# A change to a kernel

A Trainium2 kernel in raw Bass. Each change is traced through the code before it is run; then its result is given, and at the end why.

## The inputs

From the reference program:

~~~python
D_MODEL = 1024
BATCH = 1
SEQ = 512
DEPTH = 2
DEC_BATCH = 8
DEC_SEQ = 8
PAST_LEN = 4096
PAGE_SIZE = 128
N_MIXERS = 2
N_A_LAYERS = (DEPTH + 1) // 2
N_B_LAYERS = DEPTH // 2
HEAD_SIZE = 64
RWKV_HEADS = D_MODEL // HEAD_SIZE
DECAY_LORA = 64
AAA_LORA = 64
GATE_LORA = 128
GN_EPS = 6.4e-4
CONV_WIDTH = 31
LN_EPS = 1e-5
N_KEYS = 128
N_EXPERTS = N_KEYS * N_KEYS
PEER_HEADS = 8
PEER_TOPK = 16
PEER_DQ = 256
PEER_DK_HALF = PEER_DQ // 2
PEER_BLOCK = 128
RMS_EPS = 1e-6
kernel_name = "rwkv7_conformerconv_peer_hybrid_step"
_drawn_inputs = setup_inputs
def setup_inputs(seed: int = 0) -> dict:
    key = jax.random.key(seed)
    ks = iter(jax.random.split(key, 64))
    f32 = jnp.float32
    nrm = lambda shape, scale: jax.random.normal(next(ks), shape, f32) * scale
    D, A, Bn = D_MODEL, N_A_LAYERS, N_B_LAYERS
    H, N = RWKV_HEADS, HEAD_SIZE
    return {
        "x_prompt": nrm((BATCH, SEQ, D), 1.0),
        "x_sample": nrm((DEC_BATCH, DEC_SEQ, D), 1.0),
        "state_wkv": nrm((A, DEC_BATCH, H, N, N), 0.5),
        "state_shift": nrm((A, DEC_BATCH, D), 1.0),
        "state_conv": nrm((Bn, DEC_BATCH, CONV_WIDTH - 1, D), 0.5),
        "rwkv_mu": jax.random.uniform(next(ks), (A, 6, D), f32),
        "rwkv_w_rkv": nrm((A, 3, D, D), D ** -0.5),
        "rwkv_w0": nrm((A, D), 0.5) - 1.0,
        "rwkv_w1": nrm((A, D, DECAY_LORA), D ** -0.5),
        "rwkv_w2": nrm((A, DECAY_LORA, D), 0.5 * DECAY_LORA ** -0.5),
        "rwkv_a0": nrm((A, D), 0.1),
        "rwkv_a1": nrm((A, D, AAA_LORA), D ** -0.5),
        "rwkv_a2": nrm((A, AAA_LORA, D), 0.5 * AAA_LORA ** -0.5),
        "rwkv_g1": nrm((A, D, GATE_LORA), D ** -0.5),
        "rwkv_g2": nrm((A, GATE_LORA, D), GATE_LORA ** -0.5),
        "rwkv_k_k": 0.85 + nrm((A, D), 0.05),
        "rwkv_k_a": 1.0 + nrm((A, D), 0.05),
        "rwkv_r_k": nrm((A, H, N), 0.1),
        "rwkv_ln_w": 1.0 + nrm((A, D), 0.05),
        "rwkv_ln_b": nrm((A, D), 0.01),
        "rwkv_w_o": nrm((A, D, D), D ** -0.5),
        "conv_w_pw1": nrm((Bn, D, 2 * D), D ** -0.5),
        "conv_b_pw1": nrm((Bn, 2 * D), 0.01),
        "conv_w_dw": nrm((Bn, CONV_WIDTH, D), CONV_WIDTH ** -0.5),
        "conv_b_dw": nrm((Bn, D), 0.01),
        "conv_ln_g": 1.0 + nrm((Bn, D), 0.05),
        "conv_ln_b": nrm((Bn, D), 0.01),
        "conv_w_pw2": nrm((Bn, D, D), D ** -0.5),
        "conv_b_pw2": nrm((Bn, D), 0.01),
        "norm_mix": 1.0 + nrm((DEPTH, D), 0.05),
        "norm_ffn": 1.0 + nrm((DEPTH, D), 0.05),
        "peer_w_q": nrm((DEPTH, D, PEER_HEADS * PEER_DQ), D ** -0.5),
        "peer_sub_keys": nrm((DEPTH, PEER_HEADS, 2, N_KEYS, PEER_DK_HALF), PEER_DK_HALF ** -0.5),
        "peer_u": nrm((DEPTH, N_EXPERTS, D), D ** -0.5),
        "peer_v": nrm((DEPTH, N_EXPERTS, D), PEER_HEADS ** -0.5),
        "norm_final": 1.0 + nrm((D,), 0.05),
    }
def setup_inputs(seed=0):
    import zlib
    import numpy as np
    out = dict(_drawn_inputs(seed))
    spreads = {}
    factors = {'rwkv_ln_b': 2.774,
     'conv_b_pw1': 4.516,
     'conv_b_dw': 3.308,
     'conv_ln_b': 4.989,
     'conv_b_pw2': 3.636}
    for name, (base, spread) in spreads.items():
        noise = np.random.default_rng([zlib.crc32(name.encode()), seed]).standard_normal(out[name].shape)
        drawn = base * np.exp(spread * noise) if base else spread * noise
        out[name] = __import__('jax').numpy.asarray(drawn.astype(out[name].dtype))
    for name, factor in factors.items():
        out[name] = (out[name] * factor).astype(out[name].dtype)
    return out
~~~

## The kernel

This version passes the check below. Parts that the changes do not touch are left out, as marked.

~~~python
import concourse.bass as bass
from concourse import mybir
from contextlib import ExitStack
import numpy as np
F32 = mybir.dt.float32
U32 = mybir.dt.uint32
ALU = mybir.AluOpType
ACT = mybir.ActivationFunctionType
AX = mybir.AxisListType
P = 128
D = 1024
C = D // P
T = 512
SB, ST = 8, 8
NS = SB * ST
N = T + NS
HALF = N // 2
NB = T // P
HD = 64
# ... lines 20 to 31 left out
class Steps:
    def __init__(self, sem, names, start=0, a_pass_ahead=False):
        self.sem, self.names, self.next = sem, list(names), 0
        self.start = len(self.names) if a_pass_ahead else start
    def value(self, name, i=0):
        return i * len(self.names) + (self.start + self.names.index(name) + 1)
    def all_before(self, i):
        return i * len(self.names) + self.start
    def before(self, name, i):
        assert self.start == len(self.names)
        return i * len(self.names) + (self.names.index(name) + 1)
    def begin(self, engine):
        assert self.start and self.next == 0
        engine.sem_inc(self.sem, self.start)
    def at(self, name):
        assert self.names[self.next] == name, (name, self.names[self.next])
        self.next = (self.next + 1) % len(self.names)
        return self.sem
class Region:
    def __init__(self, tensor, at=0):
        self.tensor, self.at = tensor, at
    def cut(self, *shape, parts=P, dtype=F32):
        n = int(np.prod(shape))
        view = self.tensor[0:parts, self.at:self.at + n]
        self.at += n
        assert self.at <= self.tensor.shape[1], (self.at, self.tensor.shape)
        if dtype != F32:
            view = view.bitcast(dtype)
        if len(shape) == 2:
            view = view.rearrange("p (a b) -> p a b", b=shape[1])
        if len(shape) == 3:
            view = view.rearrange("p (a b c) -> p a b c", b=shape[1], c=shape[2])
        return view
def halves(view):
    return view.rearrange("p (a b) -> p a b", b=HALF)
def of_banks(psum, bank, parts=slice(0, P)):
# ... lines 68 to 70 left out
def rmsnorm(nc, K, gain, out, store=None, ahead=()):
    n = K.name()
    x_in, constants = K.x_in, K.constants
    act_s = Steps(K.sem(f"{n}_act"), [f"square{c}" for c in range(C)] + ["root"])
    pe_s = Steps(K.sem(f"{n}_pe"), [f"summed{c}" for c in range(C)])
    dve_s = Steps(K.sem(f"{n}_dve"), [f"scaled{c}" for c in range(C)])
# ... lines 77 to 79 left out
    with nc.Block() as block:
        @block.scalar
        def _(act):
# ... lines 83 to 89 left out
            act.activation(halves(root), of_banks(K.ps, 0), ACT.Sqrt,
                                      bias=K.eps[:, 0:1], scale=1.0 / D).then_inc(act_s.at("root"), 1)
# ... lines 92 to 120 left out
    K.x_in, K.constants, K.level_in = [K.sem(f"x_in{j}") for j in range(C // 2)], K.sem("constants_loaded"), K.sem("level_in")
# ... lines 122 to 132 left out
def wkv(nc, K, I, normed, low_in, xm, y_out, hid_wa, hid_g, R, xm_at, wo_done, x_back, low2, prm, low_loaded, prm_loaded, wl):
    f = lambda: R.cut(N)
    r_s, k_s, sg, sq, kk, cum, lprev, kf = f(), f(), f(), f(), f(), f(), f(), f()
    av, v_s, nrm = f(), f(), f()
    dead_at = R.at
    e_pos, e_neg, e_prev, factors = f(), f(), f(), R.cut(4, N)
    at, rt, bt, kt = (factors[:, j, :] for j in range(4))
    ba, rk = lprev, sq
    ln = R.cut(2, 2)
    sc, esc = R.cut(3 * NB + SB), K.esc
    tmp_at = R.at
    ptok = R.cut(3, NB, P)
# ... lines 145 to 147 left out
    XT, XTd = R.cut(2, NB, P), R.cut(2, NB, HD)
    g_at = R.at
    G, RB, RK = (R.cut(2, NB, P) for _ in range(3))
    state = R.cut(P)
# ... lines 152 to 155 left out
    assert Q0.at <= dead_at + 3 * N
    Q3 = Region(K.x.rearrange("p c n -> p (c n)"))
    in_turn = lambda pair, last: [pair[i % 2] for i in range(C - 1)] + [last]
    Z = Region(K.arena, xm_at)
# ... lines 160 to 169 stand in the diff
    low_mu = M.cut(C, P)
    assert M.at <= l_at + 4 * NB * HD and K.low_at >= g_at
    low, shift, new_shift = K.low, K.shift, K.new_shift
    xx = K.x
    rows_ready, shift_stored = K.sem("mix_rows_ready"), K.sem("mix_stored")
    mix_dve = Steps(K.sem("mix_dve"), ["steps"] + [f"{x}{k}" for x in ("key", "receptance", "value", "gate") for k in range(C)])
# ... lines 176 to 182 stand in the diff
            for x in steps:
                n = i + x.startswith("+") - x.startswith("-")
                if 0 <= n < C:
                    names.append(f"{x.lstrip('+-')}.{n}")
        return names + [f"{x[1:]}.{C - 1}" for x in steps if x.startswith("-")]
    pe_s = Steps(K.sem("wkv_pe"), passes("wa0 wa1 n1 n0 g",
                 ["bonus"] + [f"gram_{x}{e}" for x in ("L", "LT", "G", "RB", "RK") for e in range(2)]
                 + [x for l in range(1, LEVELS) for x in (f"y{l}_0", f"y{l}_1",
                                                         {1: "tok_v", 2: "tok_b", 3: "tok_k", LEVELS - 1: "+k0"}.get(l),
                                                         f"dXT{l}_0", f"dXT{l}_1") if x]
                 + "R0 +wa0 +wa1 U0 Y0 S0 R1 +k1 U1 Y1 S1 +r0 R2 U2 Y2 S2 +r1 +n1 +n0 R3 U3 +v0 Y3 S3 mean +v1 +g var".split()))
    act_s = Steps(K.sem("wkv_act"), passes("k0 k1 w0 a0 w1 a1 r0 r1 n1 n0 exps v0 v1 g",
                  ["gram_L0", "gram_L1"]
# ... lines 196 to 202 stand in the diff
                  + [f"XT{l}_{e}" for l in (LEVELS - 2, LEVELS - 1) for e in range(2)]
                  + "state0 +logs state1 +kf state2 state3 +kk +rk yc +factors".split()))
    pool_s = Steps(K.sem("wkv_pool"), passes("", ["s_factors", "s_copies"]
                   + [f"co{l}_{e}" for l in range(1, LEVELS - 1) for e in range(2)] + ["XT_sides"]))
    assert NB == 4 and SLEVELS == 3
    ps = K.ps
    Y_AT, D_AT = P, 2 * P
    lev = lambda l, t: K.level[:, 2 * l + t, :]
    of_head = lambda e: slice(HD * e, HD * e + HD)
    of_half = lambda h: slice(h * HALF, (h + 1) * HALF)
    of_prompt = lambda h: slice(h * T // 2, (h + 1) * T // 2)
    K_BANK, R_BANK, N_BANK, V_BANK, WA_BANK = (2, 3), (2, 3), (5, 4), (6, 7), ((4, 5), (6, 7))
    in_two = lambda view: view.rearrange("p (a b) -> p a b", a=2)
    block_half = lambda b, j: slice(b * P + j * HD, b * P + (j + 1) * HD)
    by_block = lambda view: view.rearrange("p (b f) -> p b f", b=NB)
    def later(view, l):
        if len(view.shape) == 3:
            return view.rearrange("p e (g two r) -> p e g two r", two=2, r=2 ** l)[:, :, :, 1, :]
        return view.rearrange("p (g two r) -> p g two r", two=2, r=2 ** l)[:, :, 1, :]
    def packed(view, l):
        if len(view.shape) == 3:
            return view.rearrange("p e (g r) -> p e g r", r=2 ** l)
        return view.rearrange("p (g r) -> p g r", r=2 ** l)
# ... lines 226 to 232 stand in the diff
            yield
        dve.drain()
        tt(y, y, sd[i][:, at], ALU.mult)
        yield
        dve.drain()
        dve.tensor_scalar(y, y, ln[:, i % 2, 0:1], ln[:, i % 2, 1:2], ALU.mult, ALU.add)
        yield
        dve.drain()
        tt(y, y, bon[i][:, at], ALU.add)
        yield
        dve.drain()
# ... lines 244 to 250 stand in the diff
        yield
    with nc.Block() as block:
        @block.sync
        def _(sp):
            weight = (1, 0, 2)
            sp.wait_ge(rows_ready, 1)
            sp.dma_start(I["o_shift"], new_shift).then_inc(shift_stored, 16)
            for i in range(C):
                if i < C - 1:
                    for j, name in enumerate(("k1", "r1", "v1")):
# ... lines 261 to 264 left out
                        sp.dma_start(K.w[j], I["w_rkv"][3 * (i + 1) + weight[j]]).then_inc(wl[j], 16)
                    sp.wait_ge(act_s.sem, act_s.value(f"k1.{i}"))
                    sp.wait_ge(dve_s.sem, dve_s.value(f"rk.{i}"))
                    sp.dma_start(prm, I["cpar"][i + 1]).then_inc(prm_loaded, 16)
                    sp.wait_ge(pe_s.sem, pe_s.value(f"g.{i}"))
                    sp.dma_start(low2, I["low2"][i + 1]).then_inc(low_loaded, 16)
                else:
# ... lines 272 to 285 stand in the diff
        def _(pe):
            def project(n, src, j, h, name, bank):
                for k in range(C):
                    last = pe.matmul(ps[:, bank, 0:HALF], K.w[j][:, k, :], src[:, k, of_half(h)], start=k == 0, stop=k == C - 1)
# ... lines 290 to 292 left out
            def norm_sums(n, h):
                pe.matmul(ps[:, N_BANK[h] if n else 2 + h, 0:HALF], K.headones, sq[:, of_half(h)], start=True, stop=True).then_inc(pe_s.at(f"n{h}.{n}"), 1)
# ... lines 295 to 309 left out
                        pe.wait_ge(mix_dve.sem, mix_dve.value("steps"))
# ... lines 311 to 339 left out
            def front(n):
# ... lines 341 to 359 left out
            def gate_terms(n):
                pe.wait_ge(act_s.sem, act_s.value(f"n0.{n}"))
                for h in range(2):
                    last = pe.matmul(ps[:, 4 + h, 0:HALF], low2[:, 1, :], hid_g[:, of_half(h)], start=True, stop=True)
                last.then_inc(pe_s.at(f"g.{n}"), 1)
# ... lines 365 to 373 left out
            def tokens(i, name, src, bank):
                for b in range(NB):
                    last = pe.transpose(ps[:, bank, b * P:(b + 1) * P], src[:, b * P:(b + 1) * P], K.ident)
# ... lines 377 to 386 stand in the diff
                        yield
            first_front()
            gate_terms(0)
            for i in range(C):
                ahead = front(i + 1) if i < C - 1 else output_so_far()
                def fill(count):
                    for _ in range(count):
                        next(ahead, None)
                pe.wait_ge(act_s.sem, act_s.value(f"v1.{i}"))
                pe.wait_ge(dve_s.sem, dve_s.value(f"rk.{i}"))
# ... lines 397 to 403 left out
                bank = {("G", 0): 0, ("G", 1): 1, ("RB", 0): 2, ("RB", 1): 6, ("RK", 0): 3, ("RK", 1): 7}
# ... lines 405 to 418 left out
                for l in range(1, LEVELS):
# ... lines 420 to 442 left out
                    if l == 1:
                        pe.wait_ge(dve_s.sem, dve_s.value(f"gramRB1.{i}"))
                        tokens(i, "tok_v", v_s, 6)
                    if l == 2:
                        pe.wait_ge(dve_s.sem, dve_s.value(f"gramRK1.{i}"))
                        tokens(i, "tok_b", bt, 7)
# ... lines 449 to 456 stand in the diff
                            for e in range(2):
                                for j in range(1 if corner else 2):
                                    q, width = of_head(j ^ e), HD if corner else HD // 2
                                    last = pe.matmul(ps[of_head(j), 4 * g + e, D_AT + b * width:D_AT + (b + 1) * width],
# ... lines 461 to 471 stand in the diff
                    last.then_inc(pe_s.at(f"R{b}.{i}"), 1)
                def rows_U(b):
                    pe.wait_ge(act_s.sem, act_s.value(f"R{b}.{i}"))
                    if b == 0:
# ... lines 476 to 493 stand in the diff
                pe.wait_ge(dve_s.sem, dve_s.value(f"XT{LEVELS - 1}_1.{i}"))
                rows_R(0)
                fill(3)
                rows_U(0)
                fill(3)
                rows_Y_S(0)
                fill(2)
                rows_R(1)
                fill(3)
# ... lines 503 to 541 stand in the diff
                act.wait_ge(pe_s.sem, pe_s.value(f"wa{h}.{n}"))
                w_bank, a_bank = WA_BANK[h] if n else (2, 3)
                act.activation(sg[:, of_half(h)], ps[:, w_bank, 0:HALF], ACT.Sigmoid, bias=prm[:, W0:W0 + 1]).then_inc(act_s.at(f"w{h}.{n}"), 1)
                act.activation(av[:, of_half(h)], ps[:, a_bank, 0:HALF], ACT.Sigmoid, bias=prm[:, A0:A0 + 1]).then_inc(act_s.at(f"a{h}.{n}"), 1)
# ... lines 546 to 562 left out
            def value(n, h):
                if n:
                    act.wait_ge(pe_s.sem, pe_s.value(f"v{h}.{n}"))
                    act.wait_ge(pool_s.sem, pool_s.value(f"s_copies.{n - 1}"))
                else:
                    act.wait_ge(mix_pe.sem, mix_pe.value("value"))
                act.activation(v_s[:, of_half(h)], ps[:, V_BANK[h] if n else h, 0:HALF], ACT.Copy).then_inc(act_s.at(f"v{h}.{n}"), 1)
# ... lines 570 to 579 left out
            for k in range(C):
                for j in range(2):
                    last = act.activation(low_mu[:, k, of_head(j)], low[:, k, of_head(j)], ACT.Copy,
                                          scale=K.par[:, MU0 + 3 + j, k:k + 1])
# ... lines 584 to 605 left out
            def gate_terms(n):
                act.wait_ge(pe_s.sem, pe_s.value(f"g.{n}"))
# ... lines 608 to 614 stand in the diff
                for e, bank in enumerate((6, 7)):
                    act.wait_ge(pe_s.sem, pe_s.value(f"gram_L{e}.{i}"))
                    act.activation(L[:, e], by_block(ps[:, bank, 0:NB * HD]), ACT.Copy)
                    act.activation(L_low[HD:P, e], by_block(ps[HD:P, bank, NB * HD:2 * NB * HD]), ACT.Copy).then_inc(act_s.at(f"gram_L{e}.{i}"), 1)
                for l in range(1, LEVELS):
                    for g in range(2):
# ... lines 621 to 636 stand in the diff
                rows_R(0)
                if more:
# ... lines 639 to 646 stand in the diff
                        exps(n, part)
# ... lines 648 to 655 stand in the diff
                    key_norm(n, 0)
                rows_R(3)
# ... lines 658 to 677 stand in the diff
        def _(dve):
            tt, ts, stt = dve.tensor_tensor, dve.tensor_scalar, dve.scalar_tensor_tensor
            def neighbours():
                dve.wait_ge(low_in, 32)
                hs, xs = (v[:, :, T:N].rearrange("p c (b t) -> p c b t", t=ST) for v in (normed, xx))
# ... lines 683 to 687 left out
                last.then_inc(mix_dve.at("steps"), 1)
# ... lines 689 to 691 left out
            def logs(n):
# ... lines 693 to 719 left out
            def unit_key(n):
                dve.drain()
                stt(out=kk, in0=k_s, scalar=prm[:, K_K:K_K + 1], in1=nrm, op0=ALU.mult, op1=ALU.mult).then_inc(dve_s.at(f"kk.{n}"), 1)
            def bonus_terms(n):
                dve.wait_ge(act_s.sem, act_s.value(f"r1.{n}"))
                stt(out=rk, in0=r_s, scalar=prm[:, R_K:R_K + 1], in1=kf, op0=ALU.mult, op1=ALU.mult).then_inc(dve_s.at(f"rk.{n}"), 1)
            def key_factors(n):
                dve.wait_ge(act_s.sem, act_s.value(f"exps.{n}"))
                if n:
                    dve.wait_ge(pool_s.sem, pool_s.value(f"s_copies.{n - 1}"))
                tt(ba, kk, av, ALU.mult)
                tt(kt, kf, e_neg, ALU.mult)
                dve.drain()
# ... lines 733 to 740 stand in the diff
            for k in range(C):
                mix(1, xm[1][:, k, :], k).then_inc(mix_dve.at(f"key{k}"), 1)
# ... lines 743 to 761 left out
            for i in range(C):
                n, more = i + 1, i < C - 1
                behind = last_norm(i - 1) if i else iter(())
# ... lines 765 to 767 left out
                for e in range(2):
                    dve.wait_ge(pe_s.sem, pe_s.value(f"gram_LT{e}.{i}"))
                    tt(XTd[:, e], by_block(ps[:, 4 + e, 0:NB * HD]), unsq(lev(0, 1), 1, NB), ALU.mult).then_inc(dve_s.at(f"maskLT{e}.{i}"), 1)
                dve.drain()
                for e in range(2):
                    tt(XTd[:, e], XTd[:, e], unsq(K.ident2, 1, NB), ALU.add).then_inc(dve_s.at(f"level0_{e}.{i}"), 1)
                banks = {("G", 0): 0, ("G", 1): 1, ("RB", 0): 2, ("RB", 1): 6, ("RK", 0): 3, ("RK", 1): 7}
                for name, dst, mask in (("G", G, K.m_before), ("RB", RB, K.m_upto), ("RK", RK, K.m_upto)):
                    for e in range(2):
                        dve.wait_ge(pe_s.sem, pe_s.value(f"gram_{name}{e}.{i}"))
                        tt(dst[:, e], by_block(ps[:, banks[name, e], :]), unsq(mask, 1, NB), ALU.mult).then_inc(dve_s.at(f"gram{name}{e}.{i}"), 1)
# ... lines 779 to 784 stand in the diff
                        if l < LEVELS - 1:
                            rows = later(XTd[:, :, 2 * g:2 * g + 2].rearrange("p e b f -> p e (b f)"), l)
                            tt(rows, rows, packed(ps[:, 4 * g:4 * g + 2, D_AT:D_AT + HD], l), ALU.add).then_inc(dve_s.at(f"XT{l}_{g}.{i}"), 1)
                        else:
# ... lines 789 to 811 stand in the diff
                if more:
# ... lines 813 to 816 left out
                if more:
# ... lines 818 to 820 left out
                    bonus_terms(n)
# ... lines 822 to 834 stand in the diff
            pool.wait_ge(K.level_in, 16)
            for i in range(C):
                pool.wait_ge(dve_s.sem, dve_s.value(f"factors.{i}"))
# ... lines 838 to 841 left out
                else:
                    pool.wait_ge(pool_s.sem, pool_s.value(f"XT_sides.{i - 1}"))
# ... lines 844 to 853 left out
                pool.tensor_copy(K.keep[:, i, 5, :], bon[i][:, T:N]).then_inc(pool_s.at(f"s_copies.{i}"), 1)
                for l in range(1, LEVELS - 1):
                    for g in range(2):
# ... lines 857 to 860 left out
                        pool.tensor_tensor(co[l % 2][g], L[:, :, 2 * g:2 * g + 2], unsq(unsq(lev(l, 0), 1, 2), 1, 2),
                                           ALU.mult).then_inc(pool_s.at(f"co{l}_{g}.{i}"), 1)
                pool.wait_ge(dve_s.sem, dve_s.value(f"XT{LEVELS - 2}_1.{i}"))
# ... lines 864 to 870 stand in the diff
    def until(self, row):
        while self.now < row:
            yield
def retrieval_and_conv(nc, K, I, wo_done, wo_part, x_back, last_norm_of_half):
# ... lines 875 to 877 left out
    UNITS, WIDTH, FROM = ((0, 1), (2, 3, 4)), (256, 320), (0, 256)
# ... lines 879 to 888 left out
    R = Region(K.arena)
# ... lines 890 to 913 left out
    root, inv, mean = (R.cut(WIDTH[1]) for _ in range(3))
# ... lines 915 to 994 left out
    ps = K.ps
    BANK = (5, 6)
    def cols(half):
        return slice(FROM[half], FROM[half] + WIDTH[half])
# ... lines 999 to 1021 left out
    with nc.Block() as block:
# ... lines 1023 to 1443 left out
        def _(act):
# ... lines 1445 to 1575 left out
            def conv(n, half, t):
# ... lines 1577 to 1603 left out
                for c in range(C):
                    yield from tick.until(t["ln"] + 14 + c // 2)
                    act.wait_ge(dve_b.sem, dve_b.value(f"{n}.scaled{c}"))
                    act.activation(cv[half][:, c, :], cv[half][:, c, :], ACT.Silu, bias=K.par[:, CLN_B, c:c + 1],
                                   scale=K.par[:, CLN_G, c:c + 1]).then_inc(act_b.at(f"{n}.silu{c}"), 1)
# ... lines 1609 to 1667 left out
        def _(dve):
            tt, ts, stt = dve.tensor_tensor, dve.tensor_scalar, dve.scalar_tensor_tensor
# ... lines 1670 to 1751 left out
            def linear(n, half, at, bias=None):
                for c in range(C):
# ... lines 1754 to 1758 left out
                    add = 0.0 if bias is None else K.par[:, bias, c:c + 1]
# ... lines 1760 to 1935 left out
            def beside(p):
# ... lines 1937 to 1950 left out
                yield from norm(f"m1{x}", half, t["norm"], NMIX1)
# ... lines 1952 to 1958 stand in the diff
                two = slice(2 * j, 2 * j + 2)
                tt(wo_sum[:, two, :], wo_sum[:, two, :], K.x[:, two, cols(0)], ALU.add)
            dve.drain()
# ... lines 1962 to 1968 stand in the diff
            for _ in last_norm_of_half(dve):
                pass
# ... lines 1971 to 2009 left out
        self.eps = sb("eps", [P, 3])
        self.bias_cols = sb("bias_cols", [P, 2])
        self.arena = sb("arena", [P, ARENA])
        keep = Region(self.arena, KEEP_AT)
        self.keep = keep.cut(C, KEPT * NS).rearrange("p c (k t) -> p c k t", t=NS)
        self.esc = keep.cut(C, 3 * NB + SB)
        self.ps = ctx.enter_context(nc.psum_tensor("psum", [P, 8, 512], F32))[:, :, :]
        cut = Region(self.cst)
        self.ident, self.ones, self.headones = cut.cut(P), cut.cut(P), cut.cut(P)
# ... lines 2019 to 2025 left out
    def sem(self, name):
        return self.ctx.enter_context(self.nc.semaphore(name))
# ... lines 2028 to 2034 left out
def build(nc, I):
    with ExitStack() as ctx:
        K = Kernel(nc, ctx)
# ... lines 2038 to 2040 left out
        K.small = K.arena[:, ARENA - 4 * N:ARENA]
        load_constants(nc, K, I)
        wo_done, x_back = K.sem("w_o_done"), [K.sem(f"x_back{j}") for j in range(2)]
        R = Region(K.arena, work)
        low2, prm = R.cut(2, P), R.cut(NPAR)
        low2_loaded, prm_loaded, wl = K.sem("wkv_low_loaded"), K.sem("wkv_prm_loaded"), [K.sem(f"wkv_w{j}") for j in range(3)]
        first = [(low2, I["low2"][0], low2_loaded), (prm, I["cpar"][0], prm_loaded)]
# ... lines 2048 to 2051 left out
        K.low_at = ARENA - 4 * N - C * (2 * P + 2 * SB + 1)
        X = Region(K.arena, K.low_at)
        K.low, K.shift, K.new_shift = X.cut(C, 2 * P), X.cut(C, SB), X.cut(C, 1 + SB)
        low_loaded = K.sem("low1_loaded")
        rmsnorm(nc, K, NMIX0, h, ahead=[(K.low, I["low1"], low_loaded), (K.shift, I["shift"], low_loaded)] + first)
        Y = Region(K.arena, 0)
        wo_part, last_norm_of_half = wkv(nc, K, I, h, low_loaded, xm, [Y.cut(C, T // 2), Y.cut(C, N - T // 2)], hid_wa, hid_g, R, xm_at, wo_done, x_back, low2, prm, low2_loaded, prm_loaded, wl)
# ... lines 2059 to 2078 left out
def kernel(**inputs):
# ... lines 2080 to 2124 left out
    I = {k: nc.dram_tensor(f"in_{k}", v.shape, F32, kind="ExternalInput").ap() for k, v in arrays.items()}
    I |= {k: nc.dram_tensor(f"out_{k}", s, F32, kind="ExternalOutput").ap() for k, s in outs.items()}
# ... lines 2127 to 2139 left out
~~~

## The check

Each version is built for the chip and then run in the instruction-level simulator with its race detector on. The run must end, and the outputs must be finite and agree with the reference within bounds. A version can fail by a data race, a semaphore race, a deadlock, NaN or inf, wrong values, a read of memory that it has not written, or a refusal by the build. The simulator fills memory that was never written with NaN and refuses most reads of bytes that still belong to an earlier tile.

## Change 1, to the kernel above

~~~diff
--- before.py
+++ after.py
@@ -160,10 +160,9 @@
     wo, wo_part = Z.cut(C * C, P), Z.cut(C, T // 2)
     g_s = in_turn([Q3.cut(N) for _ in range(2)], Z.cut(N))
     bon = in_turn([Q3.cut(N) for _ in range(2)], Z.cut(N))
-    y_s = Q3.cut(T)
-    sc_state, s_tmp = [Q3.cut(P) for _ in range(2)], Q3.cut(P)
-    r_tok, u_tok = Q3.cut(P), Q3.cut(P)
-    yc, ysq = ([one] * (C - 1) + [Z.cut(T)] for one in (Q3.cut(T), Q3.cut(T)))
+    but_last = lambda *shape: [Q3.cut(*shape)] * (C - 1) + [Z.cut(*shape)]
+    y_s, sc_state, s_tmp, r_tok, u_tok = but_last(T), but_last(2, P), but_last(P), but_last(P), but_last(P)
+    yc, ysq = but_last(T), but_last(T)
     sd = ysq
     assert Z.at <= xm_at + 3 * C * N
     M = Region(K.arena, tmp_at)
@@ -176,7 +175,12 @@
     mix_pe = Steps(K.sem("mix_pe"), ["hidden", "key", "receptance", "value", "gate"])
     mix_act = Steps(K.sem("mix_act"), ["scaled", "rate", "gate"])
     p_stored, zeroed = (K.sem(f"wkv_{x}") for x in ("p_stored", "zeroed"))
+    pe_first, act_first, dve_first = (K.sem(f"wkv_{x}_first") for x in ("pe", "act", "dve"))
+    y_before = K.sem("wkv_y_before")
+    WO_BANK = (2, 3, 7, 6)
     wo_loaded, wo_summed, wo_kept, y_half = (K.sem(x) for x in ("w_o_loaded", "w_o_summed", "w_o_kept", "y_half"))
+    def without(name, front, steps):
+        return [x for x in passes(front, steps) if x != name]
     def passes(front, steps):
         names = [f"{x}.0" for x in front.split()]
         for i in range(C):
@@ -196,7 +200,7 @@
                   + [x for l in range(1, LEVELS) for x in (f"y{l}_0", f"y{l}_1",
                                                           {1: "tok_v", 2: "tok_b", 3: "tok_k"}.get(l)) if x]
                   + "+k0 R0 +w0 +a0 +w1 +a1 U0 R1 U1 +k1 +exps +r0 R2 U2 +r1 +n1 +n0 R3 U3 +v0 Y +v1 ysq +g sd".split()))
-    dve_s = Steps(K.sem("wkv_dve"), passes("logs kf kk rk factors",
+    dve_s = Steps(K.sem("wkv_dve"), without(f"y.{C - 2}", "logs kf kk rk factors",
                   ["bonus"] + [f"{x}{e}" for x in ("maskLT", "level0_") for e in range(2)]
                   + [f"gram{x}{e}" for x in ("G", "RB", "RK") for e in range(2)]
                   + [f"XT{l}_{e}" for l in range(1, LEVELS - 2) for e in range(2)] + ["-y"]
@@ -226,7 +230,10 @@
     def norm_of_half(dve, i, at):
         tt, n = dve.tensor_tensor, (at.stop - at.start) // 4
         y = yc[i][:, at]
-        dve.wait_ge(act_s.sem, act_s.value(f"sd.{i}"))
+        if at.stop < T:
+            dve.wait_ge(act_first, 3)
+        else:
+            dve.wait_ge(act_s.sem, act_s.value(f"sd.{i}"))
         for k in range(4):
             quarter = sd[i][:, at.start + k * n:at.start + (k + 1) * n]
             dve.reciprocal(quarter, quarter)
@@ -244,7 +251,9 @@
         for h in range(2):
             if at.start <= h * T // 2 < at.stop:
                 last = tt(y_out[h][:, i, 0:T // 2], yc[i][:, of_prompt(h)], g_s[i][:, of_prompt(h)], ALU.mult)
-        if at.stop == T:
+        if i == C - 2:
+            last.then_inc(y_before, 1)
+        elif at.stop == T:
             last.then_inc(dve_s.at(f"y.{i}"), 1)
         else:
             last.then_inc(y_half, 1)
@@ -272,14 +281,14 @@
                     sp.wait_ge(pe_s.sem, pe_s.value(f"v1.{i}"))
                     for c in range(C):
                         sp.dma_start(wo[:, c * C:(c + 1) * C, :], I["w_o"][c]).then_inc(wo_loaded, 16)
+                    sp.wait_ge(y_before, 1)
+                    sp.wait_ge(pool_s.sem, pool_s.value(f"s_copies.{C - 1}"))
+                    for j, t in enumerate((slice(0, T // 2), slice(T // 2, N))):
+                        sp.dma_start(K.x[:, :, t], I["x"][:, :, t]).then_inc(x_back[j], 16)
                 sp.wait_ge(dve_s.sem, dve_s.value(f"state{NB - 1}.{i}"))
                 for e in range(2):
                     q = of_head(e)
                     sp.dma_start(I["o_wkv_p"][i, q], state[q, q]).then_inc(p_stored, 16)
-            sp.wait_ge(dve_s.sem, dve_s.value(f"yc.{C - 1}"))
-            sp.wait_ge(pool_s.sem, pool_s.value(f"s_copies.{C - 1}"))
-            for j, t in enumerate((slice(0, T // 2), slice(T // 2, N))):
-                sp.dma_start(K.x[:, :, t], I["x"][:, :, t]).then_inc(x_back[j], 16)
             sp.wait_ge(shift_stored, 16)
             sp.wait_ge(p_stored, C * 32)
         @block.tensor
@@ -377,10 +386,14 @@
                 last.then_inc(pe_s.at(f"{name}.{i}"), 1)
             def output_so_far():
                 pe.wait_ge(wo_loaded, 16 * C)
-                pe.wait_ge(dve_s.sem, dve_s.value(f"y.{C - 2}"))
+                pe.wait_ge(y_before, 1)
                 for c in range(C):
+                    if c == 4:
+                        pe.wait_ge(act_s.sem, act_s.value(f"tok_b.{C - 1}"))
+                    if c == 6:
+                        pe.wait_ge(act_s.sem, act_s.value(f"tok_k.{C - 1}"))
                     for k in range(C - 1):
-                        last = pe.matmul(ps[:, 4 + c // 2, of_prompt(c % 2)], wo[:, c * C + k, :], y_out[0][:, k, :],
+                        last = pe.matmul(ps[:, WO_BANK[c // 2], of_prompt(c % 2)], wo[:, c * C + k, :], y_out[0][:, k, :],
                                          start=k == 0, stop=k == C - 2)
                         if k == C - 2 and c % 2:
                             last.then_inc(wo_summed, 1)
@@ -449,8 +462,7 @@
                     if l == 3:
                         pe.wait_ge(act_s.sem, act_s.value(f"tok_v.{i}"))
                         tokens(i, "tok_k", kt, 6)
-                    if i < C - 1:
-                        fill((0, 0, 1, 1, 2, 2, 2)[l])
+                    fill((0, 0, 1, 1, 2, 2, 2)[l] if i < C - 1 else 4 if l > 2 else 0)
                     for g in range(2):
                         pe.wait_ge(act_s.sem, act_s.value(f"y{l}_{g}.{i}"))
                         for b in range(2):
@@ -461,11 +473,13 @@
                                                      XY[g][q, e, b * HD:(b + 1) * HD],
                                                      XY[g][q, 1 - e if corner else e, Y_AT + b * width:Y_AT + (b + 1) * width], start=True, stop=True)
                         last.then_inc(pe_s.at(f"dXT{l}_{g}.{i}"), 1)
+                    if i == C - 1:
+                        fill(4 if l > 2 else 0)
                 def rows_R(b):
                     t = slice(b * P, (b + 1) * P)
                     if b:
                         pe.wait_ge(dve_s.sem, dve_s.value(f"state{b - 1}.{i}"))
-                    pe.matmul(ps[:, 0, 0:P], at[:, t], sc_state[b % 2], start=True, stop=False)
+                    pe.matmul(ps[:, 0, 0:P], at[:, t], sc_state[i][:, b % 2, :], start=True, stop=False)
                     for e in range(2):
                         q = of_head(e)
                         last = pe.matmul(ps[:, 0, q], G[:, e, b, :], ptok[:, 2, b, q], start=False, stop=e == 1)
@@ -476,18 +490,18 @@
                         pe.wait_ge(pool_s.sem, pool_s.value(f"XT_sides.{i}"))
                     for e in range(2):
                         q = of_head(e)
-                        last = pe.matmul(ps[:, 0, P + HD * e:P + HD * e + HD], XT[:, e, b, :], r_tok[:, q], start=True, stop=True)
+                        last = pe.matmul(ps[:, 0, P + HD * e:P + HD * e + HD], XT[:, e, b, :], r_tok[i][:, q], start=True, stop=True)
                     last.then_inc(pe_s.at(f"U{b}.{i}"), 1)
                 def rows_Y_S(b):
                     t = slice(b * P, (b + 1) * P)
-                    pe.matmul(ps[:, 1, t], sc_state[b % 2], rt[:, t], start=True, stop=False)
+                    pe.matmul(ps[:, 1, t], sc_state[i][:, b % 2, :], rt[:, t], start=True, stop=False)
                     pe.wait_ge(act_s.sem, act_s.value(f"U{b}.{i}"))
                     for e in range(2):
-                        pe.matmul(ps[of_head(e), 1, t], u_tok[:, of_head(e)], RB[:, e, b, :], start=False, stop=False)
+                        pe.matmul(ps[of_head(e), 1, t], u_tok[i][:, of_head(e)], RB[:, e, b, :], start=False, stop=False)
                     for e in range(2):
                         last = pe.matmul(ps[of_head(e), 1, t], ptok[:, 2, b, of_head(e)], RK[:, e, b, :], start=False, stop=True)
                     last.then_inc(pe_s.at(f"Y{b}.{i}"), 1)
-                    pe.matmul(ps[:, 0, 2 * P:3 * P], ptok[:, 0, b, :], u_tok, start=True, stop=False)
+                    pe.matmul(ps[:, 0, 2 * P:3 * P], ptok[:, 0, b, :], u_tok[i], start=True, stop=False)
                     last = pe.matmul(ps[:, 0, 2 * P:3 * P], ptok[:, 1, b, :], ptok[:, 2, b, :], start=False, stop=True)
                     last.then_inc(pe_s.at(f"S{b}.{i}"), 1)
                 pe.wait_ge(act_s.sem, act_s.value(f"tok_k.{i}"))
@@ -503,39 +517,65 @@
                 rows_U(1)
                 fill(3)
                 rows_Y_S(1)
-                fill(4)
-                rows_R(2)
-                fill(3)
-                rows_U(2)
-                fill(3)
-                rows_Y_S(2)
-                fill(4)
-                rows_R(3)
-                fill(4)
-                rows_U(3)
-                fill(4)
-                rows_Y_S(3)
-                fill(4)
-                pe.wait_ge(act_s.sem, act_s.value(f"Y.{i}"))
-                pe.wait_ge(dve_s.sem, dve_s.value(f"state{NB - 1}.{i}"))
-                for h in range(2):
-                    last = pe.matmul(ps[:, h, 0:T // 2], K.headones, y_s[:, of_prompt(h)], start=True, stop=True)
-                last.then_inc(pe_s.at(f"mean.{i}"), 1)
-                for _ in ahead:
-                    pass
                 if i < C - 1:
-                    gate_terms(i + 1)
-                pe.wait_ge(act_s.sem, act_s.value(f"ysq.{i}"))
-                for h in range(2):
-                    last = pe.matmul(ps[:, h, 0:T // 2], K.headones, ysq[i][:, of_prompt(h)], start=True, stop=True)
-                last.then_inc(pe_s.at(f"var.{i}"), 1)
+                    fill(4)
+                    rows_R(2)
+                    fill(3)
+                    rows_U(2)
+                    fill(3)
+                    rows_Y_S(2)
+                    fill(4)
+                    rows_R(3)
+                    fill(4)
+                    rows_U(3)
+                    fill(4)
+                    rows_Y_S(3)
+                    fill(4)
+                    pe.wait_ge(act_s.sem, act_s.value(f"Y.{i}"))
+                    pe.wait_ge(dve_s.sem, dve_s.value(f"state{NB - 1}.{i}"))
+                    for h in range(2):
+                        last = pe.matmul(ps[:, h, 0:T // 2], K.headones, y_s[i][:, of_prompt(h)], start=True, stop=True)
+                    last.then_inc(pe_s.at(f"mean.{i}"), 1)
+                    for _ in ahead:
+                        pass
+                    if i < C - 1:
+                        gate_terms(i + 1)
+                    pe.wait_ge(act_s.sem, act_s.value(f"ysq.{i}"))
+                    for h in range(2):
+                        last = pe.matmul(ps[:, h, 0:T // 2], K.headones, ysq[i][:, of_prompt(h)], start=True, stop=True)
+                    last.then_inc(pe_s.at(f"var.{i}"), 1)
+            first, second = of_prompt(0), of_prompt(1)
+            def output_rest(some):
+                for c in some:
+                    if c % 2 == 0:
+                        pe.wait_ge(wo_kept, c // 2 + 1)
+                    last = pe.matmul(ps[:, WO_BANK[c // 2], of_prompt(c % 2)], wo[:, c * C + C - 1, :], y_out[0][:, C - 1, :],
+                                     start=True, stop=True)
+                    if c % 2:
+                        last.then_inc(wo_done, 1)
+            fill(2)
+            pe.wait_ge(act_first, 1)
+            pe.matmul(ps[:, 4, first], K.headones, y_s[i][:, first], start=True, stop=True).then_inc(pe_first, 1)
+            rows_R(2)
+            fill(2)
+            pe.wait_ge(act_first, 2)
+            pe.matmul(ps[:, 4, first], K.headones, ysq[i][:, first], start=True, stop=True).then_inc(pe_first, 1)
+            rows_U(2)
+            fill(3)
+            rows_Y_S(2)
+            fill(2)
+            rows_R(3)
+            for _ in ahead:
+                pass
+            rows_U(3)
+            rows_Y_S(3)
             pe.wait_ge(y_half, 1)
-            for c in range(C):
-                if c % 2 == 0:
-                    pe.wait_ge(wo_kept, c // 2 + 1)
-                last = pe.matmul(ps[:, 4 + c // 2, of_prompt(c % 2)], wo[:, c * C + C - 1, :], y_out[0][:, C - 1, :], start=True, stop=True)
-                if c % 2:
-                    last.then_inc(wo_done, 1)
+            output_rest(range(0, 4))
+            pe.wait_ge(act_s.sem, act_s.value(f"Y.{i}"))
+            pe.matmul(ps[:, 5, first], K.headones, y_s[i][:, second], start=True, stop=True).then_inc(pe_s.at(f"mean.{i}"), 1)
+            output_rest(range(4, C))
+            pe.wait_ge(act_s.sem, act_s.value(f"ysq.{i}"))
+            pe.matmul(ps[:, 5, first], K.headones, ysq[i][:, second], start=True, stop=True).then_inc(pe_s.at(f"var.{i}"), 1)
         @block.scalar
         def _(act):
             def decay_and_rate(n, h):
@@ -608,7 +648,7 @@
                 act.activation(halves(g_s[n]), of_banks(ps, 4), ACT.Copy).then_inc(act_s.at(f"g.{n}"), 1)
             def keep_sums(j):
                 act.wait_ge(wo_summed, j + 1)
-                act.activation(wo_part[:, 2 * j:2 * j + 2, :], in_two(ps[:, 4 + j, :]), ACT.Copy).then_inc(wo_kept, 1)
+                act.activation(wo_part[:, 2 * j:2 * j + 2, :], in_two(ps[:, WO_BANK[j], :]), ACT.Copy).then_inc(wo_kept, 1)
             gate_terms(0)
             for i in range(C):
                 n, more = i + 1, i < C - 1
@@ -621,16 +661,18 @@
                         act.wait_ge(pe_s.sem, pe_s.value(f"y{l}_{g}.{i}"))
                         f = slice(0, P + HD if l < LEVELS - 1 else 2 * P)
                         act.activation(XY[g][:, :, f], ps[:, 4 * g:4 * g + 2, f], ACT.Copy).then_inc(act_s.at(f"y{l}_{g}.{i}"), 1)
+                    if l == 5 and not more:
+                        keep_sums(0)
                     if l <= 3:
                         j, bank, name = ((2, 6, "tok_v"), (0, 7, "tok_b"), (1, 6, "tok_k"))[l - 1]
                         act.wait_ge(pe_s.sem, pe_s.value(f"{name}.{i}"))
                         act.activation(ptok[:, j], by_block(ps[:, bank, :]), ACT.Copy).then_inc(act_s.at(f"{name}.{i}"), 1)
                 def rows_R(b):
                     act.wait_ge(pe_s.sem, pe_s.value(f"R{b}.{i}"))
-                    act.activation(r_tok, ps[:, 0, 0:P], ACT.Copy).then_inc(act_s.at(f"R{b}.{i}"), 1)
+                    act.activation(r_tok[i], ps[:, 0, 0:P], ACT.Copy).then_inc(act_s.at(f"R{b}.{i}"), 1)
                 def rows_U(b):
                     act.wait_ge(pe_s.sem, pe_s.value(f"U{b}.{i}"))
-                    act.activation(u_tok, ps[:, 0, P:2 * P], ACT.Copy).then_inc(act_s.at(f"U{b}.{i}"), 1)
+                    act.activation(u_tok[i], ps[:, 0, P:2 * P], ACT.Copy).then_inc(act_s.at(f"U{b}.{i}"), 1)
                 if more:
                     act.wait_ge(prm_loaded, n * 16 + 16)
                     key(n, 0)
@@ -639,8 +681,31 @@
                     decay_and_rate(n, 0)
                     decay_and_rate(n, 1)
                 rows_U(0)
+                if not more:
+                    keep_sums(1)
                 rows_R(1)
                 rows_U(1)
+                if not more:
+                    first, second = of_prompt(0), of_prompt(1)
+                    act.wait_ge(pe_s.sem, pe_s.value(f"Y1.{i}"))
+                    act.activation(y_s[i][:, first], ps[:, 1, first], ACT.Copy).then_inc(act_first, 1)
+                    rows_R(2)
+                    act.wait_ge(dve_first, 1)
+                    act.activation(ysq[i][:, first], yc[i][:, first], ACT.Square).then_inc(act_first, 1)
+                    rows_U(2)
+                    act.wait_ge(pe_first, 2)
+                    act.activation(sd[i][:, first], ps[:, 4, first], ACT.Sqrt, bias=K.eps[:, 1:2], scale=1.0 / HD).then_inc(act_first, 1)
+                    keep_sums(2)
+                    rows_R(3)
+                    rows_U(3)
+                    keep_sums(3)
+                    act.wait_ge(pe_s.sem, pe_s.value(f"Y3.{i}"))
+                    act.activation(y_s[i][:, second], ps[:, 1, second], ACT.Copy).then_inc(act_s.at(f"Y.{i}"), 1)
+                    act.wait_ge(dve_s.sem, dve_s.value(f"yc.{i}"))
+                    act.activation(ysq[i][:, second], yc[i][:, second], ACT.Square).then_inc(act_s.at(f"ysq.{i}"), 1)
+                    act.wait_ge(pe_s.sem, pe_s.value(f"var.{i}"))
+                    act.activation(sd[i][:, second], ps[:, 5, first], ACT.Sqrt, bias=K.eps[:, 1:2], scale=1.0 / HD).then_inc(act_s.at(f"sd.{i}"), 1)
+                    break
                 if more:
                     key(n, 1)
                     for part in range(3):
@@ -648,8 +713,6 @@
                     receptance(n, 0)
                 rows_R(2)
                 rows_U(2)
-                if not more:
-                    keep_sums(0)
                 if more:
                     receptance(n, 1)
                     key_norm(n, 1)
@@ -658,20 +721,14 @@
                 rows_U(3)
                 if more:
                     value(n, 0)
-                else:
-                    keep_sums(1)
                 act.wait_ge(pe_s.sem, pe_s.value(f"Y{NB - 1}.{i}"))
-                act.activation(y_s, ps[:, 1, :], ACT.Copy).then_inc(act_s.at(f"Y.{i}"), 1)
+                act.activation(y_s[i], ps[:, 1, :], ACT.Copy).then_inc(act_s.at(f"Y.{i}"), 1)
                 if more:
                     value(n, 1)
-                else:
-                    keep_sums(2)
                 act.wait_ge(dve_s.sem, dve_s.value(f"yc.{i}"))
                 act.activation(ysq[i], yc[i], ACT.Square).then_inc(act_s.at(f"ysq.{i}"), 1)
                 if more:
                     gate_terms(n)
-                else:
-                    keep_sums(3)
                 act.wait_ge(pe_s.sem, pe_s.value(f"var.{i}"))
                 act.activation(in_two(sd[i]), ps[:, 0:2, 0:T // 2], ACT.Sqrt, bias=K.eps[:, 1:2], scale=1.0 / HD).then_inc(act_s.at(f"sd.{i}"), 1)
         @block.vector
@@ -733,8 +790,7 @@
                 tt(bt, ba, e_neg, ALU.mult)
             def make_factors(n):
                 stt(out=at, in0=kk, scalar=-1.0, in1=e_prev, op0=ALU.mult, op1=ALU.mult)
-                tt(rt, r_s, e_pos, ALU.mult)
-                dve.memset(sc_state[0], 0.0).then_inc(dve_s.at(f"factors.{n}"), 1)
+                tt(rt, r_s, e_pos, ALU.mult).then_inc(dve_s.at(f"factors.{n}"), 1)
             def last_norm(i):
                 yield from norm_of_half(dve, i, slice(0, T))
             neighbours()
@@ -779,6 +835,7 @@
                 if i:
                     dve.wait_ge(p_stored, i * 32)
                 dve.memset(state, 0.0)
+                dve.memset(sc_state[i][:, 0, :], 0.0)
                 for l in range(1, LEVELS):
                     for g in range(2):
                         dve.wait_ge(pe_s.sem, pe_s.value(f"dXT{l}_{g}.{i}"))
@@ -789,23 +846,25 @@
                             dve.tensor_copy(XT[0:HD, :, 2 * g:2 * g + 2, HD:P], ps[0:HD, 4 * g:4 * g + 2, D_AT:D_AT + P].rearrange(
                                 "p e (b f) -> p e b f", b=2)).then_inc(dve_s.at(f"XT{l}_{g}.{i}"), 1)
                     if l < LEVELS - 1:
-                        next(behind, None)
-                        next(behind, None)
+                        for _ in range(2 if more else 4):
+                            next(behind, None)
                 def update_state(b):
                     dve.wait_ge(pe_s.sem, pe_s.value(f"S{b}.{i}"))
-                    stt(out=s_tmp, in0=ps[:, 0, 2 * P:3 * P], scalar=esc[:, i, 2 * NB + b:2 * NB + b + 1], in1=K.headones,
+                    stt(out=s_tmp[i], in0=ps[:, 0, 2 * P:3 * P], scalar=esc[:, i, 2 * NB + b:2 * NB + b + 1], in1=K.headones,
                         op0=ALU.mult, op1=ALU.mult)
                     dve.drain()
-                    last = stt(out=state, in0=state, scalar=esc[:, i, NB + b:NB + b + 1], in1=s_tmp,
+                    last = stt(out=state, in0=state, scalar=esc[:, i, NB + b:NB + b + 1], in1=s_tmp[i],
                                op0=ALU.mult, op1=ALU.add)
                     if b < NB - 1:
                         dve.drain()
-                        last = ts(sc_state[(b + 1) % 2], state, esc[:, i, b + 1:b + 2], None, ALU.mult)
+                        last = ts(sc_state[i][:, (b + 1) % 2, :], state, esc[:, i, b + 1:b + 2], None, ALU.mult)
                     last.then_inc(dve_s.at(f"state{b}.{i}"), 1)
                 update_state(0)
                 if more:
                     logs(n)
                 update_state(1)
+                if not more:
+                    break
                 if more:
                     rated_key(n)
                 update_state(2)
@@ -822,13 +881,24 @@
                     dve.drain()
                     key_factors(n)
                 dve.wait_ge(pe_s.sem, pe_s.value(f"mean.{i}"))
-                stt(out=in_two(yc[i]), in0=ps[:, 0:2, 0:T // 2], scalar=-1.0 / HD, in1=in_two(y_s),
+                stt(out=in_two(yc[i]), in0=ps[:, 0:2, 0:T // 2], scalar=-1.0 / HD, in1=in_two(y_s[i]),
                     op0=ALU.mult, op1=ALU.add).then_inc(dve_s.at(f"yc.{i}"), 1)
                 if more:
                     make_factors(n)
             dve.drain()
-            for _ in norm_of_half(dve, C - 1, of_prompt(0)):
+            def centred(bank, t):
+                return stt(out=yc[i][:, t], in0=ps[:, bank, of_prompt(0)], scalar=-1.0 / HD, in1=y_s[i][:, t], op0=ALU.mult, op1=ALU.add)
+            dve.wait_ge(pe_first, 1)
+            centred(4, of_prompt(0)).then_inc(dve_first, 1)
+            first_norm = norm_of_half(dve, i, of_prompt(0))
+            for _ in range(4):
+                next(first_norm)
+            update_state(2)
+            for _ in first_norm:
                 pass
+            update_state(3)
+            dve.wait_ge(pe_s.sem, pe_s.value(f"mean.{i}"))
+            centred(5, of_prompt(1)).then_inc(dve_s.at(f"yc.{i}"), 1)
         @block.gpsimd
         def _(pool):
             pool.memset(XT, 0.0).then_inc(zeroed, 1)
@@ -864,7 +934,7 @@
                 for j in range(2):
                     last = pool.tensor_copy(XT[of_head(j), :, :, of_head(j)], XTd[of_head(j)])
                 last.then_inc(pool_s.at(f"XT_sides.{i}"), 1)
-    return (wo_part, wo_kept), lambda dve: norm_of_half(dve, C - 1, of_prompt(1))
+    return (wo_part, wo_kept, WO_BANK), lambda dve: norm_of_half(dve, C - 1, of_prompt(1))
 class Tick:
     def __init__(self):
         self.now = -1
@@ -1952,7 +2022,7 @@
                 yield from conv(f"c{x}", half, t)
                 yield from norm(f"n1{x}", half, t["norm2"], NFFN1)
             tick.now = 10 ** 6
-            wo_sum, wo_kept = wo_part
+            wo_sum, wo_kept, wo_bank = wo_part
             dve.wait_ge(x_back[0], 16)
             for j in range(C // 2):
                 dve.wait_ge(wo_kept, j + 1)
@@ -1962,7 +2032,7 @@
             for j in range(C // 2):
                 dve.wait_ge(wo_done, j + 1)
                 two = slice(2 * j, 2 * j + 2)
-                tt(K.x[:, two, cols(0)], wo_sum[:, two, :], ps[:, 4 + j, :].rearrange("p (c t) -> p c t", c=2),
+                tt(K.x[:, two, cols(0)], wo_sum[:, two, :], ps[:, wo_bank[j], :].rearrange("p (c t) -> p c t", c=2),
                    ALU.add).then_inc(dve_b.at(f"wA.into_x{j}"), 1)
             for _ in norm("n0A", 0, 0, NFFN0):
                 pass
~~~

### Trace

1. Hunks in order.
- Buffers: `but_last` puts `y_s`, `sc_state`, `s_tmp`, `r_tok`, `u_tok`, `yc`, `ysq` in Q3 (K.x) for pairs 0 to 6 and in Z for pair 7.
- Semaphores: `pe_first`, `act_first`, `dve_first`, `y_before`; `WO_BANK = (2, 3, 7, 6)`; `without` drops `y.6` from `dve_s`.
- `norm_of_half`: waits `act_first` 3 for the first half, and signals `y_before` for pair 6.
- sync: reload of K.x moved ahead, gated by `y_before` and `s_copies.7`.
- tensor: output partial sums in banks 2, 3, 7, 6 from level 3 on; pair 7 tail split into prompt halves, with sums in banks 4 and 5.
- scalar: `keep_sums` moved, split tail, `break`.
- vector: `sc_state` memset moved, four `next` calls per level in pair 7, split tail.
- Return value and the next stage use `wo_bank`.

2. Space. Q3 per partition: g 1152, bon 1152, y_s 512, sc 256, three of 128 = 384, yc and ysq 1024; total 4480 of 8*576 = 4608 elements. Z: wo 8192, wo_part 2048, g and bon 1152, y_s 512, sc 256, 384, yc and ysq 1024; total 13568 against 3*8*576 = 13824. Both fit.

3. Names and counts. `without` calls `passes` only when `dve_s` is built, after `passes` is defined. Does the DVE order still match the names? Pair 7: the XT steps, `state0`, `state1`, then `state2` inside the first-half norm, `state3`, `yc.7`, and `y.7` in the next stage (`at.stop == T`, i = 7). The first half increments `y_half`. ACT: U0 R1 U1 R2 U2 R3 U3 Y ysq sd, as listed. PE: R, U, Y, S per block, mean, var, as listed. Every visible wait for `y.6` now uses `y_before`. Counts close.

4. When does `y_before` fire? The generator has four reciprocal yields, then multiply, scale, add, output: eight steps. Four `next` per level give it after level 2 of pair 7. It needs `sd.6`, which ACT issues at the end of pair 6. PE asks for `y_before` first in the `fill(4)` of level 3, after it has issued dXT2. No cycle.

5. Is K.x still in use when SP reloads it? The old wait was `yc.7`, because the pair 7 buffers lived there. They are now in Z. Pair 6's last DVE read of Q3 is the multiply that increments `y_before`; its `sd.6` wait follows `var.6`, which follows PE's reads of the pair 6 buffers. Pool's copies are covered by `s_copies.7`, `value(f"s_copies.{C - 1}")`. The printed cuts of Q3 are all accounted for. SP reaches this after storing pair 6's state, so DVE's `p_stored` wait for 7*32 is already satisfiable. Closed.

6. Are Z's new buffers written while xm is still read? The earliest writer is `dve.memset(sc_state[i][:, 0, :], 0.0)` in pair 7, after the wait on `gram_RK1.7`. PE issues that after all of front(7), `v1.7` included, and the skill's TensorE page says matmuls start and complete in program order. The memset also precedes the XT increments that `rows_R(0)` waits for, and the skill's VectorE queue is FIFO. For pairs below 7, slot 0's last reader is `rows_Y_S(2)` of the previous pair, before the grams. Closed.

7. Partial-sum banks. The yield stands in the k loop, so there are 56 steps. Fills: levels 3 to 6 give 8 each = 32; pair 7's blocks 0 and 1 add 3, 3, 2, 3, 3 = 46; then 2, 2, 3, 2 = 55, and the drain of `ahead` takes the last. Bank 2 starts at level 3: its gram is read by DVE, and PE waited for `gramRK1` at level 2, which covers bank 3 too. Step 29 (c = 4, bank 7) waits for `tok_b`; step 43 (c = 6, bank 6) waits for `tok_k`. Levels use banks 0, 1, 4, 5. A `start` clears a whole bank's bits, but c odd starts only after c even has finished in that bank. Closed.

8. `keep_sums`. (0) needs step 14: 16 steps are issued by the end of level 4, and ACT asks after level 5. (1) needs 28, issued before level 6's dXT. (2) needs 42, issued after R1. (3) needs 56, issued after R3 and before PE's U3, while ACT asks after `rows_U(3)`. ACT's U3 needs PE's U3, which needs ACT's R3 only. No cycle.

9. Tail hand trace. PE: Y1, wait `act_first` 1 (ACT has copied `y_s` first from bank 1), sum to bank 4, `pe_first` 1, R2. DVE after state1: wait `pe_first` 1, centre, `dve_first`. ACT: R2, square, `act_first` 2. PE: sum again in bank 4, `pe_first` 2, U2. ACT: U2, sqrt, `act_first` 3. DVE: four reciprocals, `update_state(2)` after S2, which PE reaches through ACT's U2. PE's R3 waits `state2`. All satisfied; no ring.

10. PSUM conflicts in the tail. Bank 1: PE's next write is Y2, after `act_first` 1; the second ACT read follows Y3, the last writer. Bank 4: DVE reads before `dve_first`, and PE's second write follows through `act_first` 2; DVE's level 6 read of banks 4 and 5 ended at `XT6_1`. Bank 5: DVE reads after `mean`, and var follows `ysq.7`, which follows `yc.7`. Bank 0: R2 and R3 wait for `state1` and `state2`. Closed.

11. DVE hazards. The skill warns that a same-engine read after write is not safe without a fence. `centred` is followed by the reciprocals of `sd`, then `dve.drain()` before `y` is read. State update 2 to 3 is separated by the norm's drains. `y_half` comes after the last multiply, and PE waits for it before `output_rest`. The `i` after the loops is 7 in both engines, and the closures stay bound.

12. Next stage. DVE reads `ps[:, wo_bank[j], :]` after `wo_done` j+1, in the order the banks were filled. The first-half norm uses `BANK[0]` = 5, whose last wkv reader is ACT's `sd.7`, ahead of the next stage's ACT work. The second-half norm reads `sd` and `yc` at new Z offsets (12544 to 13568). Whether other work of that stage writes those bytes, or banks 2 and 3, before then stands in left-out lines.

13. Weighing. Counts, order, space and bank use close in the printed lines. The riskiest new access is the early reload of K.x; `sp.wait_ge(y_before, 1)` with pair 7's buffers in Z closes it. What is left is the unseen layout of the next stage. The forecast is a pass.

Verdict before the run: it passes the check (chance of passing: 73 in 100).

### Result

The version passed the check. It also gave the right result on a Trainium2 chip.

## Why change 1 passed

A near version failed with a data race:

~~~text
RaceCondition: Single-core race (core 0)
WRITE(arena) without proper synchronization with prior op READ(arena) which is PE instruction #3263, but this WRITE is only synchronized with PE instructions through #3262.
Prior Instruction I-4058 :  PE Matmult out=[dt.float32@psum_set+3584:[[4096, 128], [1, 288]]] in=[dt.float32@arena_set+16727:[[42346, 128], [1, 288]], dt.float32@wbuf_set+2816:[[3456, 128], [1, 128]]] start_tensor_calc=False stop_tensor_calc=False tile_size=(128, 128) tile_position=(0, 0) 
Current Instruction I-6311 : DVE Memset out=[dt.float32@arena_set+16823:[[42346, 128], [1, 128]]] mode=Const constant=0  update:S[wkv_dve]++1
~~~

From that version to this one (the hunks that bear on the fault; 6 others are left out):

~~~diff
--- before.py
+++ after.py
@@ -786,6 +791,5 @@
             def make_factors(n):
                 stt(out=at, in0=kk, scalar=-1.0, in1=e_prev, op0=ALU.mult, op1=ALU.mult)
-                tt(rt, r_s, e_pos, ALU.mult)
-                dve.memset(sc_state[n][:, 0, :], 0.0).then_inc(dve_s.at(f"factors.{n}"), 1)
+                tt(rt, r_s, e_pos, ALU.mult).then_inc(dve_s.at(f"factors.{n}"), 1)
             def last_norm(i):
                 yield from norm_of_half(dve, i, slice(0, T))
@@ -832,4 +836,5 @@
                     dve.wait_ge(p_stored, i * 32)
                 dve.memset(state, 0.0)
+                dve.memset(sc_state[i][:, 0, :], 0.0)
                 for l in range(1, LEVELS):
                     for g in range(2):
~~~

The place most easily broken is the zeroing of pair 7's first `sc_state` slot. `but_last` puts that slot in Z, over `xm`.

The near version zeroed it in `make_factors(n)` with `dve.memset(sc_state[n][:, 0, :], 0.0)`. For n = 7 that runs in pair 6, after DVE's wait on `mean.6`. PE issues the rest of front(7), `v1.7` included, around and after that mean.

The message names both ends. The memset carries `S[wkv_dve]++1` and writes arena 16823 to 16950. The matmult reads 16727 to 17014. Its output at 3584 is bank 7, which is `V_BANK[1]`, the second half of the value projection. By the cuts, the slot sits 8192 + 2048 + 1152 + 512 = 11904 into Z, so the read is the third `xm` buffer, k = 4, second half. DVE was synchronised through #3262, and the reader is #3263.

Here `dve.memset(sc_state[i][:, 0, :], 0.0)` comes after the wait for `gram_RK1`. PE waits for ACT's `v1.7` before the grams, so every `xm` read has finished. The deciding rule is the message's: a write must be synchronised with the prior read of those bytes. The skill's TensorE page adds that matmuls complete in program order.

The trace in hindsight. The forecast was right. Step 6 decided it: it names `dve.memset(sc_state[i][:, 0, :], 0.0)` as the earliest writer among the new Z buffers and orders it behind `v1.7`, exactly the pair of accesses that raced in the near version.



The recount agrees: 4480 of 4608, 13568 of 13824, eight generator steps, 56 output steps with starts at 29 and 43, and 46 then 55 fills.

Step 13 ranked the `K.x` reload as riskiest; the near run shows the Z zeroing as the access that actually broke.

Step 12 left open who else writes Z's 12544 to 13568, or banks 2 and 3, in left-out lines. The pass settles that for the simulator, and the right chip result shows no harm in that run.

To carry over. When a buffer is moved into a region that still holds another operand, find its earliest write, initialising memsets for the next iteration included, and check that the write waits for the last read of the old operand.
